# A change to a kernel

A Trainium2 kernel in Tile. Each change is traced through the code before it is run; then its result is given, and at the end why.

## The inputs

From the reference program:

~~~python
D_MODEL = 1024
BATCH = 1
SEQ = 256
DEPTH = 1
CHUNK = 64
N_HEADS_A = 4
HEAD_DIM_A = 64
WIDTH_A = N_HEADS_A * 2 * HEAD_DIM_A
Q_BLOCK = 128
N_HEADS_B = 8
HEAD_DIM_B = 64
WIDTH_B = N_HEADS_B * HEAD_DIM_B
N_PREV_CHUNKS = 8
REL_CLIP = 128
IN_COLS = 3 * WIDTH_A + 3 * WIDTH_B + 2 * D_MODEL
N_EXPERTS = 32
TOP_K = 4
D_FF = 1024
SWIGLU_ALPHA = 1.702
SWIGLU_LIMIT = 7.0
EXPERT_BLOCK = 128
DEEPNORM_ALPHA = (2 * DEPTH) ** 0.25
DEEPNORM_BETA = (8 * DEPTH) ** -0.25
LN_EPS = 1e-5
DEPTH_2 = 2
CONV_DIM = D_MODEL // 2
CONV_WIDTH = 3
HG_HEADS = 4
HG_DK = 128
HG_DV = (D_MODEL // 2) // HG_HEADS
HG_FDIM = HG_HEADS * HG_DK
HG_WIDTH = HG_HEADS * HG_DV
SB_HEADS = 16
SB_HEAD_DIM = D_MODEL // SB_HEADS
SB_WIDTH = SB_HEADS * SB_HEAD_DIM
D_FF_2 = 4 * D_MODEL
N_EVEN = (DEPTH_2 + 1) // 2
N_ODD = DEPTH_2 // 2
AB_IN = 3 * CONV_DIM + 2 * HG_FDIM + 2 * HG_WIDTH
AB_MIX = CONV_DIM + HG_WIDTH
EPS = 1e-6
_drawn_inputs = setup_inputs
def setup_inputs(seed=0):
    out = dict(first_inputs(seed))
    for name, value in second_inputs(seed + 1).items():
        if name != "x":
            out[name + "_2"] = value
    return out
def setup_inputs(seed=0):
    import zlib
    import numpy as np
    out = dict(_drawn_inputs(seed))
    spreads = {}
    factors = {'b_gate': 8.0,
     'lambda_q1': 24.707,
     'lambda_k1': 3.845,
     'lambda_q2': 4.682,
     'lambda_k2': 6.963,
     'subln_w': 5.234,
     'rel_bias': 8.0,
     'w_branch_b': 2.9,
     'b_router': 8.0,
     'b_exp_in': 8.0,
     'b_exp_out': 8.0,
     'norm_mix_2': 4.687,
     'norm_mlp_2': 23.16,
     'hg_norm_2': 64.0,
     'lb_logits_2': 7.597,
     'q_norm_2': 200.0,
     'k_norm_2': 200.0,
     'w_qkv_2': 8.0,
     'w_out_c_2': 8.0}
    for name, (base, spread) in spreads.items():
        noise = np.random.default_rng([zlib.crc32(name.encode()), seed]).standard_normal(out[name].shape)
        drawn = base * np.exp(spread * noise) if base else spread * noise
        out[name] = __import__('jax').numpy.asarray(drawn.astype(out[name].dtype))
    for name, factor in factors.items():
        out[name] = (out[name] * factor).astype(out[name].dtype)
    return out
~~~

## The kernel

This version passes the check below. Parts that the changes do not touch are left out, as marked.

~~~python
import math
from contextlib import ExitStack
import concourse.bass as bass
import concourse.tile as tile
from concourse import mybir
from concourse.bass import ds
from concourse._compat import with_exitstack
F32 = mybir.dt.float32
F32R = mybir.dt.float32r
I32 = mybir.dt.int32
U32 = mybir.dt.uint32
AF = mybir.ActivationFunctionType
ALU = mybir.AluOpType
AX = mybir.AxisListType
ET = mybir.EngineType
NE = 32
CAP = 64
ALPHA = 2.0 ** 0.25
LAM_INIT = 0.8 - 0.6 * math.exp(0.0)
NEG = -1.0e30
class Fill:
    def __init__(self):
        self.q = []
        self.rate = 1.0
        self.due = 0.0
    def add(self, g):
        self.q.append(g)
    def tick(self):
        self.due += self.rate
        while self.due >= 1.0:
            self.due -= 1.0
            self.one()
    def one(self):
        while self.q:
            try:
                next(self.q[0])
                return True
            except StopIteration:
                self.q.pop(0)
        return False
    def drain(self):
        while self.one():
            pass
        self.due = 0.0
class Spare:
    def __init__(self, first, second):
        self.first, self.second = first, second
    def __getitem__(self, key):
        _, r, c = key
        if r == 0:
            return self.first[:, c]
        q = c.start // 1024
        return self.second[q][:, c.start - 1024 * q:c.stop - 1024 * q]
# ... lines 54 to 60 left out
):
    nc = tc.nc
    V, S, G, T = nc.vector, nc.scalar, nc.gpsimd, nc.tensor
    PSUM = bass.MemoryType.PSUM
    const = ctx.enter_context(tc.tile_pool(name="const", bufs=1))
    act = ctx.enter_context(tc.tile_pool(name="act", bufs=1))
    ring = ctx.enter_context(tc.tile_pool(name="ring", bufs=3))
    wsp = ctx.enter_context(tc.tile_pool(name="wsp", bufs=2))
    t2 = ctx.enter_context(tc.tile_pool(name="t2", bufs=8))
    accp = ctx.enter_context(tc.tile_pool(name="accp", bufs=5))
    sm = ctx.enter_context(tc.tile_pool(name="sm", bufs=10))
    pp = ctx.enter_context(tc.tile_pool(name="pp", bufs=4, space=PSUM))
    dram = ctx.enter_context(tc.tile_pool(name="dram", bufs=1, space=bass.MemoryType.DRAM))
    def bank(name="bank", tag="b"):
        return pp.tile([128, 512], F32, tag=tag, name=name)
    def tmp(name, n=512, dt=F32):
        return t2.tile([128, 512], dt, tag="t", name=name)[:, :n]
    def small(name, n=32):
        return sm.tile([128, 64], F32, tag="m", name=name)[:, :n]
    def bc_rows(src, n):
        return bass.AP(tensor=src.tensor, offset=src.offset, ap=[[0, 128], [1, n]])
    def rows_of(src, n, w=128):
        return bass.AP(tensor=src.tensor, offset=src.offset, ap=[[w, n], [1, w]])
# ... lines 84 to 87 left out
    x_tm = act.tile([128, 2, 1024], F32, name="x_tm")
    h1 = act.tile([128, 2, 1024], F32, name="h1")
    bcs = act.tile([128, 2, 1024], F32, name="bcs")
# ... lines 91 to 94 left out
    ident = const.tile([128, 128], F32, name="ident")
# ... lines 96 to 98 left out
    def wload(src, shape_str, pool=None, parts=1, pin=False, **kw):
        s = (pool or ring).tile([128, 4096], F32, tag="w", name="w")
        n = 1
        for d in src.shape[1:]:
            n *= d
        view = s[:, 0:n].rearrange(shape_str, **kw)
        k = src.shape[1] // parts
        for i in range(parts):
            ins = nc.sync.dma_start(view[:, i * k:(i + 1) * k], src[:, i * k:(i + 1) * k])
            mark["SP"] = ins.ins
            if pin:
                keep(ins)
        return view
    def wcols(w, c0, ncol, k0=0, kc=8, pool=None, parts=1, pin=False):
        return wload(w[k0 * 128:(k0 + kc) * 128, c0:c0 + ncol].rearrange("(k p) n -> p k n", p=128),
                     "p (k n) -> p k n", k=kc, pool=pool, parts=parts, pin=pin)
# ... lines 115 to 119 left out
    raw1, raw2, rb = [accp.tile([128, 512], F32, tag="a", name=n) for n in ("raw1", "raw2", "rb")]
# ... lines 121 to 135 left out
    zero = const.tile([128, 1], F32, name="zero")
    V.memset(zero, 0.0)
    mhalf = const.tile([128, 1], F32, name="mhalf")
    V.memset(mhalf, -0.5)
    def rsqrt(dst, src, eps, scale=1.0):
        n = dst.shape[1]
        v, y, u = small("rsq_v", n), small("rsq_y", n), small("rsq_u", n)
        V.tensor_scalar(v, src, scale, eps, op0=ALU.mult, op1=ALU.add)
        V.tensor_scalar(u.bitcast(I32), v.bitcast(I32), 1, None, op0=ALU.arith_shift_right)
        V.tensor_scalar(y.bitcast(I32), u.bitcast(I32), -1.0, 1597463007.0, op0=ALU.mult, op1=ALU.add)
        for i in range(3):
            V.tensor_tensor(u, y, y, op=ALU.mult)
            V.scalar_tensor_tensor(u, v, -0.5, u, op0=ALU.mult, op1=ALU.mult)
            V.scalar_tensor_tensor(dst if i == 2 else y, u, 1.5, y, op0=ALU.add, op1=ALU.mult)
    def rsqrt_g(dst, src, eps, scale=1.0):
        n = dst.shape[1]
        v = small("rsq_v", n)
        V.tensor_scalar(v, src, scale, eps, op0=ALU.mult, op1=ALU.add)
        mark["G"] = G.tensor_tensor(dst, v, mhalf.to_broadcast([128, n]), op=ALU.pow).ins
    def stats(src, t, mv, name):
        st = small(name + "st", 12).rearrange("p (a k) -> p a k", a=2)
        for a in range(2):
            V.bn_stats(st[:, a, :], src[:, a * 512:(a + 1) * 512])
        return V.bn_aggr(mv[:, t, :], st).ins
    def split(hi, lo, src):
        mark["S"] = S.copy(hi, src).ins
        mark["V"] = V.tensor_tensor(lo, src, hi.bitcast(F32), op=ALU.subtract).ins
        return mark["V"]
    def two(a, c):
        return a[:, c:c + 2, :].rearrange("p a t -> p (a t)")
    def fm(src, evac, name, c0=0, n=8, tag="b"):
        for c in range(c0, c0 + n, 2):
            p = bank(name, tag)
            for t in range(2):
                for cc in range(2):
                    T.transpose(p[:, cc * 256 + t * 128:cc * 256 + (t + 1) * 128], src(t, c + cc), ident)
            last = evac(c, p)
            if c == c0:
                mark["first"] = last
        return last
    def evac_affine(xh, xl, g, b, keep=None):
        def f(c, p):
            v = tmp("aff") if keep is None else two(keep, c)
            S.activation(v[:, 0:256], p[:, 0:256], AF.Identity, bias=b[:, c:c + 1], scale=g[:, c:c + 1])
            V.tensor_scalar(v[:, 256:512], p[:, 256:512], g[:, c + 1:c + 2], b[:, c + 1:c + 2],
                            op0=ALU.mult, op1=ALU.add)
            if xh is not None:
                return split(two(xh, c), two(xl, c), v)
        return f
    hold, ready, deferred = [], [], []
    def wsplit(ws, k, n0):
        if ready:
            return ready.pop(0)
        wh = wsp.tile([128, 2, 512], F32R, tag="wh", name="wh")
        wl = wsp.tile([128, 2, 512], F32R, tag="wl", name="wl")
        with ExitStack() as held:
            for ins in hold.pop(0) if hold else ():
                held.enter_context(tc.issue_after(ins))
            split(wh, wl, ws[:, k:k + 2, n0:n0 + 512])
        return wh, wl
    def gemm_a(xh, xl, wk, outs, first=True, last=True):
        n = len(wk)
        for i in range(0, n, 2):
            ws, k, n0, _ = wk[i]
# ... lines 200 to 229 left out
    def whole(ws, n0=0, ks=range(8)):
        return [(ws, k, n0, k) for k in ks]
    def gemm_wide(ah, al, tiles, outs, side=iter(()), done=lambda n, t: None, cut=False):
        for i, (ws, c) in enumerate(tiles):
            if i == len(tiles) - 1:
                gemm_tail(ah, al, ws, c, outs, first=i == 0, done=done, cut=cut)
                return
            for n in range(2):
                gemm_a(ah, al, [(ws, k, 512 * n, c + k) for k in range(4)], outs[n], first=i == 0, last=False)
            next(side, None)
            fill.drain()
    def pieces(n, t, split=True):
        return [slice(0, 256), slice(256, 512)] if split and n == 1 and t == 1 else [slice(0, 512)]
# ... lines 243 to 262 left out
    def banks(name):
        return [bank(name, "g") for _ in range(2)]
    st1 = ExitStack()
    st2 = ExitStack()
    ring2 = st2.enter_context(tc.tile_pool(name="ring2", bufs=4, reuse_waits="tile"))
    ring3 = st2.enter_context(tc.tile_pool(name="ring3", bufs=1, reuse_waits="tile"))
    p1 = st1.enter_context(tc.tile_pool(name="p1", bufs=1))
    bias_b0 = p1.tile([128, 5, 256], F32, name="bias")
    xhl = ring2.tile([128, 2, 8, 256], F32R, tag="w", name="xhl")
    ohl = ring2.tile([128, 2, 2, 4, 256], F32R, tag="w", name="ohl")
    qk = ring2.tile([128, 4096], F32, tag="w", name="qk")
    vab = ring2.tile([128, 4096], F32, tag="w", name="vab")
    wa_t1 = ring3.tile([128, 2, 4, 512], F32, tag="w", name="wa")
# ... lines 276 to 278 left out
    def bias_b(h):
        return bias_b0[:, h] if h < 5 else bias_b1[:, h - 5]
# ... lines 281 to 292 left out
    vT0 = const.tile([128, 16], F32, name="vT0")
# ... lines 294 to 299 left out
    def spread(*srcs, eng=nc.sync):
        for i, v in enumerate(srcs):
            n = 2048 // len(srcs)
            eng.dma_start(bflat[:, i * n:(i + 1) * n], bc_rows(v, n))
    slot_i = const.tile([128, 64], F32, name="slot_i")
    G.iota(slot_i, pattern=[[1, 64]], base=0, channel_multiplier=0, allow_small_or_imprecise_dtypes=True)
    def qk_block(ws, i):
        o = banks("qkp")
        end = gemm_b(xh, xl, ws, 0, o)
        for m in range(2):
            dst = two(qkT[:, i], 2 * m)
            if i % 2 == 0:
                moved = S.activation(dst, o[m], AF.Copy, scale=0.125)
            else:
                moved = S.copy(dst, o[m])
        return end, moved.ins
    def v_block(ws, dst):
        o = banks("vp")
        gemm_a(xh, xl, whole(ws), o)
        for t in range(2):
            S.copy(dst[:, t], o[t])
# ... lines 321 to 323 left out
    with tc.issue_after(first_end):
        vT = const.tile([128, 128], F32, name="vT")
# ... lines 326 to 328 left out
        abT = const.tile([128, 96], F32, name="abT")
# ... lines 330 to 333 left out
    with tc.issue_after(after_v):
# ... lines 335 to 337 left out
        extd = dram.tile([8, 384], F32, name="extd")
# ... lines 339 to 342 left out
    with tc.issue_after(after_v), tc.issue_after(after_s):
        u_lt = const.tile([128, 128], F32, name="u_lt")
        V.tensor_scalar(u_lt, jp[:, 0:128], 0.0, None, op0=ALU.is_gt)
        ones = const.tile([128, 128], F32, name="ones")
# ... lines 347 to 351 left out
    with tc.issue_after(after_v), tc.issue_after(first_move):
        lam = const.tile([128, 1], F32, name="lam")
# ... lines 354 to 359 left out
        sub8 = const.tile([128, 1], F32, name="sub8")
        V.tensor_scalar(sub8, vT[:, 100:101], 1.0 - LAM_INIT, None, op0=ALU.mult)
    rtoe = h1.rearrange("p t n -> p (t n)").rearrange("p (h k) -> p h k", h=8)
    def softmax_pair(s, ps, bias_aps, nk, l, slope=1.0):
        for c in range(2):
            V.scalar_tensor_tensor(s[:, c, :nk], bias_aps[c], slope, ps[c][:, :nk], op0=ALU.mult, op1=ALU.add)
        m = small("smx", 2)
        V.tensor_reduce(m, s[:, :, :nk], axis=AX.X, op=ALU.max)
        nm_ = small("nm", 2)
        V.tensor_scalar(nm_, m, -1.0, None, op0=ALU.mult)
        for c in range(2):
            S.activation(s[:, c, :nk], s[:, c, :nk], AF.Exp, bias=nm_[:, c:c + 1], accum_out=l[:, c:c + 1])
    def scores(a, h, t):
        nk = 128 * (t + 1)
        ps = []
        for c in range(2):
            p = bank("sc")
            T.matmul(p[:, :nk], qkT[64 * c:64 * c + 64, a, h, t * 128:(t + 1) * 128],
                     qkT[64 * c:64 * c + 64, a + 1, h, 0:nk], start=True, stop=True)
            ps.append(p)
        return nk, ps
    def chain_a():
        ss = [small("ss", 4) for _ in range(2)]
        units = [(t, h) for t in range(2) for h in range(4)]
        held = {}
# ... lines 385 to 397 left out
        def second(u):
            t, h = u
            s = held.pop(u)
            p = bank("aT")
            for kt in range(t + 1):
                T.transpose(p[:, kt * 128:(kt + 1) * 128], s[:, 0, kt * 128:(kt + 1) * 128], ident)
            aT = tmp("aT", 256)
            S.copy(aT[:, :128 * (t + 1)], p[:, :128 * (t + 1)])
            held[u] = s, aT
        def third(u):
            t, h = u
            s, aT = held.pop(u)
            o = bank("oa")
            for kt in range(t + 1):
                T.matmul(o[:, 0:128], aT[:, kt * 128:(kt + 1) * 128], vA[:, kt, h * 128:(h + 1) * 128],
                         start=kt == 0, stop=kt == t)
            V.tensor_copy(oA[:, t, h * 128:(h + 1) * 128], o[:, 0:128])
            S.activation(s[:, 1, 0:128], o[:, 0:128], AF.Square, accum_out=ss[t][:, h:h + 1])
        def fin(t):
            r4 = small("r4", 4)
            rsqrt(r4, ss[t], 1e-5, 1.0 / 128.0)
            o3 = oA[:, t].rearrange("p (h d) -> p h d", h=4)
            V.tensor_tensor(o3, o3, r4[:, :, None].to_broadcast([128, 4, 128]), op=ALU.mult)
            p = bank("oaT")
            for h in range(4):
                T.transpose(p[:, h * 128:(h + 1) * 128], oA[:, t, h * 128:(h + 1) * 128], ident)
            v = tmp("oaS")
            V.tensor_scalar(v, p, sub8, None, op0=ALU.mult)
            split(ohl[:, 0, 0, :, t * 128:(t + 1) * 128], ohl[:, 0, 1, :, t * 128:(t + 1) * 128],
                  v.rearrange("p (h q) -> p h q", h=4))
        for i in range(len(units) + 2):
            if i < len(units):
                first(units[i])
                yield
            if 0 < i <= len(units):
                second(units[i - 1])
            if i > 1:
# ... lines 435 to 440 left out
    def chain_b():
        pT, held = {}, {}
        def first(j, t):
            nk, ps = scores(2, j, t)
            s = tmp("sB").rearrange("p (c k) -> p c k", c=2)
            l, r = small("l", 2), small("r", 2)
            softmax_pair(s, ps, [bias_b(2 * j + c)[:, 256 - nk:256] for c in range(2)], nk, l)
            V.reciprocal(r, l)
            for c in range(2):
                V.tensor_scalar(s[:, c, :nk], s[:, c, :nk], r[:, c:c + 1], None, op0=ALU.mult)
            held[j, t] = s
# ... lines 452 to 464 left out
        def third(j, t):
            if t:
                o = bank("ob")
                for c in range(2):
                    h = 2 * j + c
                    T.matmul(o[64 * c:64 * c + 64, 0:256], vB[:, 0, h * 64:(h + 1) * 64], pT[j][c][:, 0, :],
                             start=True, stop=False)
                    T.matmul(o[64 * c:64 * c + 64, 128:256], vB[:, 1, h * 64:(h + 1) * 64], pT[j][c][:, 1, 128:256],
                             start=False, stop=True)
                split(ohl[:, 1, 0, j, :], ohl[:, 1, 1, j, :], o[:, 0:256])
        units = [(j, t) for j in range(4) for t in range(2)]
        for i in range(len(units) + 2):
            if i < len(units):
                first(*units[i])
                yield
            if 0 < i <= len(units):
                second(*units[i - 1])
            if i > 1:
                third(*units[i - 2])
            yield
    silu_c = const.tile([128, 8], F32, name="silu_c")
    qsel = const.tile([128, 1], F32, name="qsel")
    V.tensor_reduce(qsel, ident[:, 0:128:32], axis=AX.X, op=ALU.add)
    modT = [const.tile([128, 48], F32, name=f"modT{l}") for l in range(2)]
    scl = [const.tile([128, 2, 8], F32, name=f"scl{l}") for l in range(2)]
    def ada_pool(pool, kp=4):
        return [lambda i: pool.tile([128, kp, 512], F32, tag="wa", name="wa"), True, kp]
    ada_ring = [lambda i: wa_t1[:, i], True, 4]
    pending = []
    def ada(items, late=True):
        def finish(l, j, acc, tag):
            v, hf = divmod(j, 2)
            p = bank("ada", tag)
            c = 8 * v + 4 * hf
            for q in range(4):
                T.matmul(p[:, q:q + 1], acc[:, q * 128:(q + 1) * 128], qsel, start=q == 0, stop=q == 3,
                         skip_group_check=True)
            V.tensor_tensor(modT[l][:, c:c + 4], p[:, 0:4], abT[:, 48 * l + c:48 * l + c + 4], op=ALU.add)
            if v in (1, 4) and hf:
                i = v // 3
                V.scalar_tensor_tensor(scl[l][:, i, :], modT[l][:, 8 * v:8 * v + 8], 1.0,
                                       vT[:, 32 + 16 * i + 8 * l:40 + 16 * i + 8 * l], op0=ALU.add, op1=ALU.mult)
        def flush(h):
            if h[1] // 2 in (2, 5):
                pending.append(h)
            else:
                finish(*h)
        def load(l, j, i, pin=False):
            w = ada_ring[0](i)
            r = 128 * ada_ring[2]
            ins = nc.gpsimd.dma_start(w, ada_w_2[l, r * i:r * (i + 1), 512 * j:512 * (j + 1)]
                                      .rearrange("(k p) n -> p k n", p=128))
            if pin:
                keep(ins)
            return w
        held, got = [], None
        for n, (l, j, tag) in enumerate(items):
            if len(held) > 2:
                flush(held.pop(0))
            if late and n == len(items) - 1:
                while held:
                    flush(held.pop(0))
                yield
            if got is None:
                got = [load(l, j, i, True) for i in range(2)]
                yield
            kp = ada_ring[2]
            nxt = []
            pa = bank("adp", tag)
            for i in range(8 // kp):
                for r in range(kp):
                    k = kp * i + r
                    q = 32 * (k % 4)
                    T.matmul(pa[q:q + 32, :], silu_c[:, k:k + 1].to_broadcast([128, 32]), got[i][:, r, :],
                             start=k < 4, stop=k >= 4, skip_group_check=True)
                if i + 2 < 8 // kp:
                    got.append(load(l, j, i + 2))
                elif ada_ring[1] and n + 1 < len(items):
                    nxt.append(load(*items[n + 1][0:2], i + 2 - 8 // kp))
            acc = accp.tile([128, 512], F32, tag="a", name="adacc")
            S.copy(acc, pa)
            got = nxt or None
            held.append((l, j, acc, tag))
            yield
# ... lines 549 to 551 left out
    def finish_rows(last=False):
        if last:
            late_rows.extend(gate_row(*h) for h in drain(iter(())))
        while late_rows:
            late_rows.pop(0)()
    def gate_cols(j):
        return gate[:, j // 6, 512 * (j % 2):512 * (j % 2) + 512]
    def gate_row(l, j, acc, tag):
        p = bank("ada", tag)
        g = gate_cols(j)
        keep(T.matmul(p, qsel.to_broadcast([128, 128]), acc, start=True, stop=True))
        return lambda: V.tensor_tensor(g, g, p, op=ALU.add)
    def drain_into(side):
        for _ in side:
            pass
    def drain(side):
        drain_into(side)
        taken = list(pending)
        pending.clear()
        return taken
# ... lines 572 to 596 left out
    rr = const.tile([128, 2, 32], F32, name="rr")
    gw = const.tile([128, 2, 32], F32, name="gw")
    cnt = const.tile([128, 32], F32, name="cnt")
    wr = const.tile([128, 8, 32], F32, name="wr")
    brt = const.tile([128, 32], F32, name="brt")
# ... lines 602 to 638 left out
    def evac_plain(c, p):
        split(two(xh, c), two(xl, c), p)
    fm(lambda t, c: mg[:, t, c * 128:(c + 1) * 128], evac_plain, "mT")
    wo = [wcols(w_out[0], 0, 1024, k0=4 * i, kc=4, pool=ring, pin=True) for i in range(2)]
    spread(ln1_g, ln1_b)
    o = [banks("wo") for _ in range(2)]
    def join(n, t):
        V.scalar_tensor_tensor(x_tm[:, t, 512 * n:512 * (n + 1)], x_tm[:, t, 512 * n:512 * (n + 1)], ALPHA, o[n][t],
                               op0=ALU.mult, op1=ALU.add)
# ... lines 648 to 650 left out
    i8 = const.tile([128, 2, 8], U32, name="i8")
    f8 = small("f8", 16).rearrange("p (t k) -> p t k", t=2)
    Mr = const.tile([128, 2, 32], F32R, name="M")
    M = Mr.bitcast(F32)
# ... lines 655 to 658 left out
    bi = accp.tile([128, 512], F32, tag="a", name="bi")
    keep(nc.sync.dma_start(bi, b_exp_in[0].rearrange("e (q n) -> (e q) n", q=4)))
    first_acc = [(bank("pg", "g"), bank("pu", "g")) for _ in range(2)]
    def expert_bias(p, oh, q, pin=lambda i: i, halves=(0, 1)):
        for hv in halves:
            pin(T.matmul(p[64 * hv:64 * hv + 64, :], oh[:, q + hv:q + hv + 1].to_broadcast([128, 64]), bi,
                         start=True, stop=False))
    def first_bias(e, i, halves=(0, 1)):
        expert_bias(first_acc[e][i], ident[:, 4 * e:4 * e + 4], 2 * i, keep, halves)
    pl = bank("lg")
    h1T = [tmp("h1T") for _ in range(4)]
    mv = small("ln1mv", 4).rearrange("p (t k) -> p t k", t=2)
    rs = small("ln1r", 2)
    for t in range(2):
        stats(x_tm[:, t], t, mv, "ln1")
        rsqrt_g(rs[:, t:t + 1], mv[:, t, 1:2], 1e-5)
        normed = V.tensor_scalar(x_tm[:, t], x_tm[:, t], mv[:, t, 0:1], rs[:, t:t + 1], op0=ALU.subtract, op1=ALU.mult).ins
    first_bias(0, 0)
    for t in range(2):
        for hf in range(2):
            p = bank("h1T")
            for c in range(4):
                keep(T.transpose(p[:, c * 128:(c + 1) * 128], x_tm[:, t, (4 * hf + c) * 128:(4 * hf + c + 1) * 128],
                                 ident))
            if hf:
                S.copy(h1T[2 * t + 1], p)
            else:
                V.tensor_copy(h1T[2 * t], p)
        if t == 0:
            with tc.issue_after(normed):
                V.tensor_tensor(h1[:, 0], x_tm[:, 0], bcs[:, 0], op=ALU.mult)
        for k in range(8):
            keep(T.matmul(pl[:, 32 * t:32 * t + 32], h1T[2 * t + k // 4][:, (k % 4) * 128:(k % 4 + 1) * 128], wr[:, k, :], start=k == 0,
                          stop=k == 7, skip_group_check=True))
        V.tensor_tensor(lg[:, t], pl[:, 32 * t:32 * t + 32], brt, op=ALU.add)
        V.max(m8[:, t], lg[:, t])
        V.max_index(i8[:, t], m8[:, t], lg[:, t])
        V.tensor_copy(f8[:, t], i8[:, t])
        V.tensor_scalar(Mr[:, t], slot_i[:, 0:32], f8[:, t, 0:1], None, op0=ALU.is_equal)
        for j in range(1, 4):
            V.scalar_tensor_tensor(Mr[:, t], slot_i[:, 0:32], f8[:, t, j:j + 1], M[:, t],
                                   op0=ALU.is_equal, op1=ALU.add)
    with tc.issue_after(mark["G"]):
        G.tensor_tensor(h1[:, 1], x_tm[:, 1], bcs[:, 0], op=ALU.mult)
        for t in (1, 0):
            G.tensor_tensor(h1[:, t], h1[:, t], bcs[:, 1], op=ALU.add)
    first_bias(0, 1)
    first_bias(1, 0)
    pr = bank("rank")
    keep(T.matmul(pr[:, 0:64], ur, Mr.rearrange("p t e -> p (t e)"), start=True, stop=False, skip_group_check=True))
    keep(T.matmul(pr[:, 32:64], onr, Mr[:, 0], start=False, stop=False, skip_group_check=True))
    keep(T.matmul(pr[:, 64:96], onr, Mr[:, 0], start=False, stop=False, skip_group_check=True))
    keep(T.matmul(pr[:, 64:96], onr, Mr[:, 1], start=False, stop=True, skip_group_check=True))
    V.scalar_tensor_tensor(rr, pr[:, 0:64].rearrange("p (t e) -> p t e", t=2), 1.0, M, op0=ALU.add, op1=ALU.mult)
    V.tensor_scalar(rr, rr, -1.0, None, op0=ALU.add)
    first_bias(1, 1)
    V.tensor_copy(cnt, pr[:, 64:96])
    st1.close()
    bo = []
    def load_bo():
        for n in range(2):
            bo.append(accp.tile([128, 512], F32, tag="a", name="bo")[0:32])
            nc.gpsimd.dma_start(bo[n], b_exp_out[0, :, 512 * n:512 * (n + 1)])
    n_tile = [0]
    def w_exp(e, only2=False):
        wi = w_exp_in[0, e] if isinstance(e, int) else w_exp_in[0, ds(e, 1)].rearrange("o k n -> (o k) n")
        wo_ = w_exp_out[0, e] if isinstance(e, int) else w_exp_out[0, ds(e, 1)].rearrange("o k n -> (o k) n")
        def pick():
            if only2:
                return ring2
            m = n_tile[0]
            n_tile[0] += 1
            return (ring2, ring, ring2, ring2, ring, ring3, ring, ring2)[m % 8] if m < 119 else (
                ring, ring, ring, ring2, ring2, ring3, ring2, ring2)[(m + 1) % 8]
        def tin(i):
            return wload(wi[i * 256:(i + 1) * 256, :].rearrange("(p r) n -> p r n", r=2), "p (r n) -> p r n", r=2,
                         pool=pick(), pin=not only2 and n_tile[0] <= 8,
                         parts=2 if isinstance(e, int) and e == NE - 1 and i > 1 else 1)
        def tout(i):
            return wload(wo_[i * 512:(i + 1) * 512, :].rearrange("(p r) n -> p r n", r=4), "p (r n) -> p r n", r=4,
                         pool=pick(), pin=not only2 and n_tile[0] <= 8,
                         parts=4 if isinstance(e, int) and e == NE - 1 and i == 1 else 1)
        def spare():
            src = wi[512:768, :].rearrange("(p r) n -> p r n", r=2)
            a = x_tm.rearrange("p t n -> p (t n)")
            b = [wsp.tile([128, 1024], F32, tag="wl", name="ws") for _ in range(2)]
            keep(nc.sync.dma_start(a, src[:, 0]))
            for q in range(2):
                keep(nc.sync.dma_start(b[q], src[:, 1, 1024 * q:1024 * (q + 1)]))
            return Spare(a, b)
        if isinstance(e, int) and e == 1:
            return [lambda: tin(0), lambda: tin(1), spare, lambda: tin(3)] + [lambda i=i: tout(i) for i in range(2)]
        return [lambda i=i: tin(i) for i in range(4)] + [lambda i=i: tout(i) for i in range(2)]
    def w_all(ld):
        w = [f() for f in ld]
        return w[0:4], w[4:6]
    def gather(rank_aps, pin=lambda i: i):
        n = len(rank_aps)
        xg = wsp.tile([128, 8, 128], F32, tag="wh", name="xg")
        sel = tmp("sel", 256).rearrange("p (t s) -> p t s", t=2)
        for t in range(2):
            for a in range(n):
                mark["sel"] = V.tensor_scalar(sel[:, t, a * 64:(a + 1) * 64], slot_i, rank_aps[a][:, t:t + 1], None,
                                              op0=ALU.is_equal).ins
        w = 64 * n
        for hf in range(2):
            p = bank("xg")
            for kc in range(4):
                i, r = divmod(4 * hf + kc, 2)
                for t in range(2):
                    pin(T.matmul(p[:, kc * 128:kc * 128 + w], h1[:, t, 256 * i + r:256 * (i + 1):2], sel[:, t, 0:w],
                                 start=t == 0, stop=t == 1))
            S.copy(xg[:, 4 * hf:4 * hf + 4, 0:w], p.rearrange("p (k s) -> p k s", k=4)[:, :, 0:w])
        return xg
    def spread_sel(rank_ap, gate_ap):
        sd = tmp("sd", 256).rearrange("p (t s) -> p t s", t=2)
        for t in range(2):
            for d_ in range(2):
                V.tensor_scalar(sd[:, t, d_ * 64:(d_ + 1) * 64], slot_i, rank_ap[:, t:t + 1], gate_ap[:, t:t + 1],
                                op0=ALU.is_equal, op1=ALU.mult)
        p2_ = bank("sT")
        for t in range(2):
            T.transpose(p2_[:, t * 128:(t + 1) * 128], sd[:, t], ident)
        sT = tmp("sTs", 256)
        S.copy(sT, p2_[:, 0:256])
        return sT
    def expert(xg, a, sel_, oh, tin, tout, mid=None, acc=None, sums=None, ahead=None):
        sT = sel_()
        pg_, pu_ = acc or (bank("pg", "g"), bank("pu", "g"))
        if acc is None:
            expert_bias(pg_, oh, 0)
            expert_bias(pu_, oh, 2)
        for i in range(4):
            for r, p, b0 in ((0, pg_, 0), (0, pu_, 1024), (1, pg_, 0), (1, pu_, 1024)) if i < 3 else (
                    (0, pg_, 0), (1, pg_, 0), (0, pu_, 1024), (1, pu_, 1024)):
                for hv in range(2):
                    up = T.matmul(p[64 * hv:64 * hv + 64, :], xg[:, 2 * i + r, a * 64:(a + 1) * 64],
                                  tin[i][:, r, b0 + hv * 512:b0 + (hv + 1) * 512], start=False, stop=i == 3 and r == 1)
            if i == 0:
                mark["up"] = up.ins
# ... lines 799 to 802 left out
        def take_sum(t, after):
            if sums is not None:
                with tc.issue_after(after):
                    for j in range(2):
                        p = bank("pc", "bg"[t])
                        T.matmul(p, ident, facc[:, t, j * 512:(j + 1) * 512], start=True, stop=False)
                        sums[t, j] = p
# ... lines 810 to 826 left out
        py = bank("py")
        for i in range(2):
            for r in range(4):
                for j in range(2):
                    T.matmul(py[64 * j:64 * j + 64, :], aT[:, r * 128 + i * 64:r * 128 + (i + 1) * 64],
                             tout[i][:, r, j * 512:(j + 1) * 512], start=i == 0 and r == 0, stop=i == 1 and r == 3)
        ys = tmp("ys")
        S.copy(ys, py)
        for t in range(2):
            pc = []
            for j in range(2):
                p = sums[t, j] if sums else bank("pc")
                T.matmul(p, sT[64 * j:64 * j + 64, t * 128:(t + 1) * 128], ys[64 * j:64 * j + 64, :],
                         start=not sums, stop=True)
                pc.append(p)
            for j in range(0 if sums else 2):
                f = facc[:, t, j * 512:(j + 1) * 512]
                V.tensor_tensor(f, f, pc[j], op=ALU.add)
    xg = gather([rr[:, :, 0]], keep)
    first_sel = mark["sel"]
    nm = small("nmx", 2)
# ... lines 848 to 858 left out
    def facc_init():
        next(ada0, None)
        with tc.issue_after(first_sel):
            for t in range(2):
                V.tensor_scalar(facc[:, t], h1[:, t], ALPHA, None, op0=ALU.mult)
    def ln2_rows():
        for i, v in enumerate((ln2_g, ln2_b)):
            for n in range(2):
                row = tmp("row")[0:1]
                nc.gpsimd.dma_start(row, rows_of(v[0:1, 512 * n:512 * (n + 1)], 1, 512))
                p = bank("row")
                T.matmul(p, ones[0:1, :], row, start=True, stop=True)
                S.copy(x_tm[:, i, 512 * n:512 * (n + 1)], p)
    def out_bias():
        pg = bank("gT")
        for t in range(2):
            T.transpose(pg[0:32, t * 128:(t + 1) * 128], gw[:, t], ident)
        gT = tmp("gTs", 256)
        V.tensor_copy(gT[0:32], pg[0:32, 0:256])
        for t in range(2):
            for n in range(2):
                p = bank("fi")
                T.matmul(p, gT[0:32, t * 128:(t + 1) * 128], bo[n], start=True, stop=True)
                f = facc[:, t, n * 512:(n + 1) * 512]
                V.tensor_tensor(f, f, p, op=ALU.add)
    tab = const.tile([128, 2, 16], F32, name="tab")
    ti = const.tile([128, 20], I32, name="ti")
    row_f = const.tile([128, 1], F32, name="row_f")
    lbl = const.tile([128, 2, 4], F32, name="lbl")
    late = ctx.enter_context(tc.tile_pool(name="late", bufs=1, side="right"))
    u_gt = late.tile([128, 128], F32R, name="u_gt")
    zmask = late.tile([128, 128], F32R, name="zmask")
    st_m = ExitStack()
    masks = st_m.enter_context(tc.tile_pool(name="mask", bufs=1, side="right")).tile([128, 5, 128], I32, name="masks")
    def later_consts():
        G.iota(row_f, pattern=[[1, 1]], base=0, channel_multiplier=1, allow_small_or_imprecise_dtypes=True)
        nb = small("nb", 32)
        V.tensor_scalar(nb, cnt, float(CAP), None, op0=ALU.is_gt)
        for m in (2, 3):
            V.scalar_tensor_tensor(nb, cnt, float(m * CAP), nb, op0=ALU.is_gt, op1=ALU.add)
        cum = small("cum", 32)
        V.tensor_tensor_scan(cum, ones[:, 0:32], nb, 0.0, op0=ALU.mult, op1=ALU.add)
        pre = small("pre", 32)
        V.tensor_tensor(pre, cum, nb, op=ALU.subtract)
        ia = tmp("ia").rearrange("p (j e) -> p j e", j=16)
        ib = tmp("ib").rearrange("p (j e) -> p j e", j=16)
        jb = slot_i[:, 0:16, None].to_broadcast([128, 16, 32])
        V.tensor_tensor(ia, jb, pre[:, None, :].to_broadcast([128, 16, 32]), op=ALU.is_ge)
        V.tensor_tensor(ib, jb, cum[:, None, :].to_broadcast([128, 16, 32]), op=ALU.is_lt)
        V.tensor_tensor(ia, ia, ib, op=ALU.mult)
        V.tensor_tensor(ib, ia, slot_i[:, None, 0:32].to_broadcast([128, 16, 32]), op=ALU.mult)
        V.tensor_reduce(tab[:, 0], ib, axis=AX.X, op=ALU.add)
        V.tensor_tensor(ib, ia, pre[:, None, :].to_broadcast([128, 16, 32]), op=ALU.mult)
        V.tensor_reduce(tab[:, 1], ib, axis=AX.X, op=ALU.add)
        V.tensor_tensor(tab[:, 1], slot_i[:, 0:16], tab[:, 1], op=ALU.subtract)
        V.tensor_scalar(tab[:, 1], tab[:, 1], 1.0, float(CAP), op0=ALU.add, op1=ALU.mult)
        V.tensor_copy(ti[:, 0:16], tab[:, 0])
        V.tensor_copy(ti[:, 16:17], cum[:, 31:32])
        jp2 = tmp("jp2", 128, I32)
        G.iota(jp2, pattern=[[1, 128]], base=0, channel_multiplier=-1)
        V.tensor_scalar(u_gt, jp2, 0.0, None, op0=ALU.is_lt)
        V.tensor_scalar(zmask, jp2, 0.0, NEG, op0=ALU.is_le, op1=ALU.mult)
        col = tmp("col", 128, I32)
        G.iota(col, pattern=[[1, 128]], base=0, channel_multiplier=0)
        row_i = small("row_i", 1).bitcast(I32)
        G.iota(row_i, pattern=[[1, 1]], base=0, channel_multiplier=1)
        for i, sh in enumerate((4, 3, 2, 1, 0)):
            ci, ri = tmp("ci", 128, I32), small("ri", 1).bitcast(I32)
            V.tensor_scalar(ci, col, sh, None, op0=ALU.arith_shift_right)
            V.tensor_scalar(ri, row_i, sh, None, op0=ALU.arith_shift_right)
            rf = small("rf", 1)
            V.tensor_copy(rf, ri)
            V.tensor_scalar(masks[:, i, :], ci, rf, None, op0=ALU.is_equal)
        for i in range(4):
            V.tensor_tensor(masks[:, i, :], masks[:, i, :], masks[:, i + 1, :], op=ALU.subtract)
            V.tensor_tensor(masks[:, i, :], masks[:, i, :], u_lt, op=ALU.mult)
        lb = small("lb", 12).rearrange("p (a c) -> p a c", a=3)
        lmx = small("lmx", 4)
        lt = vT[:, 88:100].rearrange("p (a c) -> p a c", a=3)
        V.tensor_tensor(lmx, lt[:, 0], lt[:, 1], op=ALU.max)
        V.tensor_tensor(lmx, lmx, lt[:, 2], op=ALU.max)
        V.tensor_tensor(lb, lt, lmx[:, None, :].to_broadcast([128, 3, 4]), op=ALU.subtract)
        S.activation(lb, lb, AF.Exp)
        lsum = small("lsum", 4)
        V.tensor_tensor(lsum, lb[:, 0], lb[:, 1], op=ALU.add)
        V.tensor_tensor(lsum, lsum, lb[:, 2], op=ALU.add)
        V.reciprocal(lsum, lsum)
        V.tensor_tensor(lbl[:, 0], lb[:, 0], lsum, op=ALU.mult)
        V.tensor_scalar(lbl[:, 1], lbl[:, 0], -1.0, 1.0, op0=ALU.mult, op1=ALU.add)
    sums, xg1 = {}, []
    def after_first():
        with tc.issue_after(mark["up"]):
            xg1.append(gather([rr[:, :, 1]]))
        facc_init()
    last_acc, last_sel = [], []
    def before_last():
        ee = NE - 1
        with tc.issue_after(mark["ups"]):
            last_acc.extend([bank("pg", "g"), bank("pu", "g")])
            for i in range(2):
                expert_bias(last_acc[i], ident[:, 4 * ee:4 * ee + 4], 2 * i)
            last_sel.append(spread_sel(rr[:, :, ee], gw[:, :, ee]))
    def pairs_of(e0, e1, xg, got=None):
        for e in range(e0, e1, 2):
            nxt = None
            for a in range(2):
                ee = e + a
                ld = w_exp(ee)
                if got is not None:
                    w = got + [f() for f in ld[3:]]
                    got = None
                    tin, tout = w[0:4], w[4:6]
                else:
                    tin, tout = w_all(ld)
                if ee == 1:
                    xg = xg1.pop()
                mid = {0: after_first, 2: load_bo, 4: ln2_rows, 6: out_bias}.get(ee)
                acc = first_acc[ee] if ee < 2 else last_acc if ee == NE - 1 else None
                expert(xg, a if e else 0, last_sel.pop if ee == NE - 1 else lambda: spread_sel(rr[:, :, ee], gw[:, :, ee]),
                       ident[:, 4 * ee:4 * ee + 4], tin, tout, mid, acc, sums if ee == NE - 1 else None,
                       before_last if ee == NE - 2 else None)
                if a == 0 and e + 2 < NE:
                    with tc.issue_after(mark["up"]):
                        nxt = gather([rr[:, :, e + 2 + b] for b in range(2)])
            xg = nxt
            if e == 0:
                later_consts()
        return xg
    xg = pairs_of(0, 20, xg)
    got = [f() for f in w_exp(20)[0:3]]
    with tc.issue_after(mark["SP"]):
        n_over = nc.values_load(ti[0:1, 16:17], min_val=0, max_val=15)
    with tc.For_i(0, n_over, 1) as it:
        eo = nc.values_load(ti[0:1, ds(it, 1)], engines=(ET.SP,), min_val=0, max_val=NE - 1)
        cur = small("cur", 2)
        V.tensor_copy(cur, tab[:, :, ds(it, 1)].rearrange("p a o -> p (a o)"))
        oh = small("oh", 32)
        V.tensor_scalar(oh, slot_i[:, 0:32], cur[:, 0:1], None, op0=ALU.is_equal)
        e4, ohc = small("e4", 4), small("ohc", 4)
        V.tensor_scalar(e4[:, 0:1], cur[:, 0:1], 4.0, None, op0=ALU.mult)
        V.tensor_scalar(e4, slot_i[:, 0:4], e4[:, 0:1], None, op0=ALU.add)
        V.tensor_scalar(ohc, e4, row_f, None, op0=ALU.is_equal)
        sel2 = small("sel2", 64).rearrange("p (t e) -> p t e", t=2)
        rk, gk = small("rk", 2), small("gk", 2)
        for src, dst in ((rr, rk), (gw, gk)):
            V.tensor_tensor(sel2, src, oh[:, None, :].to_broadcast([128, 2, 32]), op=ALU.mult)
            V.tensor_reduce(dst, sel2, axis=AX.X, op=ALU.add)
        V.tensor_scalar(rk, rk, cur[:, 1:2], None, op0=ALU.subtract)
        xo = gather([rk])
        tin, tout = w_all(w_exp(eo, only2=True))
        expert(xo, 0, lambda: spread_sel(rk, gk), ohc, tin, tout)
    pairs_of(20, NE, xg, got)
    w_ahead = [wcols(w_in_ab_2[0], 2048, 512), wcols(w_in_ab_2[0], 1536, 512), wcols(w_in_ab_2[0], 2560, 512)]
    st2.close()
    xr = facc
    st3 = ExitStack()
    p3 = st3.enter_context(tc.tile_pool(name="p3", bufs=1, reuse_waits="tile"))
    xhl = p3.tile([128, 2, 8, 256], F32R, name="xhl3")
    xh, xl = xhl[:, 0], xhl[:, 1]
    def norm_fm(l, i, ws, side, tag="b", rtag="g", order=((0, 0), (0, 1), (1, 0), (1, 1)),
                early=False):
        ss = small("nss", 6).rearrange("p (t n) -> p t n", t=2)
        rs, v = small("nrs", 2), small("nv", 2)
        ps = [bank("nT", tag) for _ in range(4)]
        pb, rb = bank("rb", rtag), tmp("rb", 256)
        sp = [[wsp.tile([128, 2, 512], F32R, tag=w, name=w) for w in ("wh", "wl")] for _ in range(2)]
        ready.extend(sp)
        gates = drain(iter(()))
        rows = []
        if early:
            for q in range(2):
                keep(S.copy(sp[q][0], ws[:, 2 * q:2 * q + 2, 0:512]))
            rows.append(gate_row(*gates.pop(0)))
        for n, t in order:
            if (n, t) == order[2] and not early:
                keep(S.copy(sp[0][0], ws[:, 0:2, 0:512]))
            for cs in pieces(n, t, not early):
                cols = slice(n * 512 + cs.start, n * 512 + cs.stop)
                q = n + (cs.start > 0)
                keep(S.activation(h1[:, t, cols], xr[:, t, cols], AF.Square, scale=1.0 / 32.0,
                                  accum_out=ss[:, t, q:q + 1]))
        if not early:
            keep(S.copy(sp[1][0], ws[:, 2:4, 0:512]))
        for n, t in order:
            for c in range(4 * n, 4 * n + 4):
                keep(T.transpose(ps[c // 2][:, (c % 2) * 256 + t * 128:(c % 2) * 256 + (t + 1) * 128],
                                 xr[:, t, c * 128:(c + 1) * 128], ident))
        for t in range(2):
            nv = V.scalar_tensor_tensor(v[:, t:t + 1], ss[:, t, 0:1], 1e-6, ss[:, t, 1:2], op0=ALU.add, op1=ALU.add)
            if t == 1 and not early:
                nv = V.tensor_tensor(v[:, t:t + 1], v[:, t:t + 1], ss[:, t, 2:3], op=ALU.add)
            last = G.tensor_tensor(rs[:, t:t + 1], v[:, t:t + 1], mhalf, op=ALU.pow)
# ... lines 1051 to 1065 left out
        def col(a, c):
            return a[:, c:c + 1]
# ... lines 1068 to 1076 left out
    def resid(o, t, n, i, store=False):
        for cs in pieces(n, t):
            cols = slice(512 * n + cs.start, 512 * n + cs.stop)
            y = tmp("res")[:, 0:cs.stop - cs.start]
            V.tensor_tensor(y, o[:, cs], gate[:, i, cols], op=ALU.mult)
            xa = xr[:, t, cols]
            mark["x"] = V.tensor_tensor(xa, xa, y, op=ALU.add).ins
            if store:
                nc.sync.dma_start(out[0, t * 128:(t + 1) * 128, cols], xa)
    def mlp(l, last, w_first, items, then=lambda side: None):
        with tc.tile_pool(name="pm", bufs=2, reuse_waits="tile") as pm, tc.tile_pool(name="ram", bufs=2, reuse_waits="tile") as ram:
            ada_ring[:] = ada_pool(ram)
            acc = [[bank("acc") for _ in range(2)] for _ in range(2)]
            def up(f):
# ... lines 1091 to 1095 left out
                hh = pm.tile([128, 2, 4, 256], F32R, tag="hh", name="hh")
# ... lines 1097 to 1118 left out
    p4 = st.enter_context(tc.tile_pool(name="p4", bufs=1, reuse_waits="tile"))
    hq, hk, hb, hE, hM = [p4.tile([128, 4, 256], F32, name=f"fq{i}") for i in range(5)]
    yhl = p4.tile([128, 2, 8, 256], F32R, name="yhl")
    yh, yl = yhl[:, 0], yhl[:, 1]
    vv, sg_ = h1[:, 0].rearrange("p (t n) -> p t n", t=2), h1[:, 1].rearrange("p (t n) -> p t n", t=2)
    AT = p4.tile([128, 2, 4, 128], F32, name="AT")
    A01 = p4.tile([128, 4, 128], F32, name="A01")
    uu = p4.tile([128, 4, 258], F32, name="uu")
    cvs = [p4.tile([128, 512], F32, name=f"cv{m}") for m in range(2)]
    mv = small("ln2mv", 4).rearrange("p (t k) -> p t k", t=2)
    rs = small("ln2r", 2)
    def centre(t):
        for n in range(2):
            cols = slice(512 * n, 512 * (n + 1))
            V.scalar_tensor_tensor(xr[:, t, cols], sums[t, n], mv[:, t, 0:1], x_tm[:, 0, cols], op0=ALU.subtract,
                                   op1=ALU.mult)
# ... lines 1135 to 1147 left out
    ada_ring[:] = ada_pool(st.enter_context(tc.tile_pool(name="ra4", bufs=2, reuse_waits="tile")))
# ... lines 1149 to 1170 left out
    def flat(a):
        return a.rearrange("p h t -> p (h t)")
    def pairs(t, lhs, rhs):
        p = bank("lv")
        for h in range(4):
            T.matmul(p[:, h * 128:(h + 1) * 128], lhs[:, h, t * 128:(t + 1) * 128],
                     rhs[:, h, t * 128:(t + 1) * 128], start=True, stop=True)
        return p.rearrange("p (h t) -> p h t", h=4)
    def upper(a, sz):
        return a.rearrange("p (n s) -> p n s", s=sz)[:, :, sz // 2:]
# ... lines 1181 to 1257 left out
    def hg_cols(c0, name, w=None, wide=False):
        w = wcols(w_in_ab_2[0], c0, 512) if w is None else w
        o = banks(name)
        if wide:
            gemm_a(xh, xl, whole(w), o)
        else:
            gemm_b(xh, xl, w, 0, o)
        return o
# ... lines 1266 to 1300 left out
    def proj_out(l, ah, al, w, order, side):
        tiles = [(wcols(w, 0, 1024, k0=4 * i, kc=4), 4 * i) for i in order]
        o = [banks("po") for _ in range(2)]
        gemm_wide(ah, al, tiles, o, side, lambda n, t: resid(o[n][t], t, n, 0), cut=True)
        w_first = wcols(mlp_w1_2[l], 0, 512)
        norm_fm(l, 1, w_first, side)
        return w_first
    def second_norm(side):
        w = [wcols(w_qkv_2[0], 1024 * i, 512) for i in range(2)]
        norm_fm(1, 0, w[0], side, "g", "b")
        return w
# ... lines 1312 to 1316 left out
    p5 = st.enter_context(tc.tile_pool(name="p5", bufs=1, reuse_waits="tile"))
    vv = h1
    qk5 = p5.tile([128, 2, 2, 512], F32, name="qk5")
    qkT5 = p5.tile([128, 2, 8, 256], F32, name="qkT5")
    ohl5 = p5.tile([128, 2, 8, 256], F32R, name="ohl5")
    io = st_m.enter_context(tc.tile_pool(name="io", bufs=1, side="right")).tile([128, 2, 128], F32R, name="io")
# ... lines 1323 to 1325 left out
    zp = st.enter_context(tc.tile_pool(name="zp", bufs=2, reuse_waits="tile"))
    ada_ring[:] = ada_pool(st.enter_context(tc.tile_pool(name="ra5", bufs=2)), 2)
    ada1 = ada([(1, j, "g" if j > 9 else "b") for j in (7, 8, 9, 10, 11)])
    next(ada1, None)
    def qk_half(i, hf):
        wq = wcols(w_qkv_2[0], 1024 * i + 512 * hf, 512) if hf else w_first[i]
        o = banks("qk5")
        gemm_a(xh, xl, whole(wq), o)
        finish_rows(i == 0 and hf == 1)
        def evac():
            for t in range(2):
                S.copy(qk5[:, i, t], o[t])
                sq = tmp("sq")
                S.activation(sq, o[t], AF.Square)
                V.tensor_reduce(ss5[hf][:, i, t], sq.rearrange("p (h d) -> p h d", h=8), axis=AX.X, op=ALU.add)
        deferred.append(evac)
    def v_half(hf):
        wv = wcols(w_qkv_2[0], 2048 + 512 * hf, 512)
        o = banks("v5")
        gemm_a(xh, xl, whole(wv), o)
        for t in range(2):
            S.copy(vv[:, t, 512 * hf:512 * (hf + 1)], o[t])
    ss5 = [small("ss5", 32).rearrange("p (i t h) -> p i t h", i=2, t=2) for _ in range(2)]
    def chain_s(hf):
# ... lines 1350 to 1361 left out
            def ev(c, p, i=i):
                V.tensor_scalar(two(qkT5[:, i], 4 * hf + c), p, vT[:, 101 + i:102 + i],
                                0.125 if i == 0 else 1.0, op0=ALU.mult, op1=ALU.mult)
            fm(lambda t, c, i=i: qk5[:, i, t, c * 128:(c + 1) * 128], ev, "qkT5", n=4)
            yield
        held = {}
        def first(c):
            Z = zp.tile([128, 2, 384], F32, tag="Z", name="Z")
            E = zp.tile([128, 2, 384], F32, tag="E", name="E")
            L = zp.tile([128, 2, 384], F32, tag="L", name="L")
# ... lines 1372 to 1388 left out
            Lh, Ll = [zp.tile([128, 2, 384], F32R, tag=n[0], name=n) for n in ("Eh", "Ll")]
            split(Lh, Ll, L)
            held[c] = Z, (Lh, Ll)
        def second(c):
            Z, Ls = held[c]
            p0, p1 = [bank("pl").rearrange("p (a k) -> p a k", a=2) for _ in range(2)]
            p1 = p1[:, :, 0:128]
            for i, l in enumerate(Ls):
                T.matmul(p0, u_gt, l[:, :, 0:256], start=i == 0, stop=False, skip_group_check=True)
                T.matmul(p0[:, :, 128:256], ones_r, l[:, :, 256:384], start=False, stop=i == 1, skip_group_check=True)
                T.matmul(p1, u_gt, l[:, :, 256:384], start=i == 0, stop=i == 1, skip_group_check=True)
            V.tensor_tensor(Z[:, :, 0:256], Z[:, :, 0:256], p0, op=ALU.subtract)
            V.tensor_tensor(Z[:, :, 256:384], Z[:, :, 256:384], p1, op=ALU.subtract)
            S.activation(Z, Z, AF.Exp)
        def third(c):
            Z, _ = held.pop(c)
            po = bank("po5")
            for a in range(2):
                h = 2 * c + a
                T.matmul(po[64 * a:64 * a + 64, 0:256], vv[:, 0, h * 64:(h + 1) * 64], Z[:, a, 0:256],
                         start=True, stop=False)
                T.matmul(po[64 * a:64 * a + 64, 128:256], vv[:, 1, h * 64:(h + 1) * 64], Z[:, a, 256:384],
                         start=False, stop=True)
            split(ohl5[:, 0, c], ohl5[:, 1, c], po[:, 0:256])
# ... lines 1413 to 1442 left out
_INS = ['x', 'ln_in_g', 'ln_in_b', 'w_in', 'b_gate', 'lambda_q1', 'lambda_k1', 'lambda_q2', 'lambda_k2',
# ... lines 1444 to 1447 left out
_OUTS = [((1, 256, 1024), 'float32')]
def kernel(**inputs):
# ... lines 1450 to 1456 left out
    for name in _INS:
        a = _np.ascontiguousarray(inputs[name])
        arrays[f"in_{name}_dram"] = a
        args.append(nc.dram_tensor(f"in_{name}_dram", a.shape, _mybir.dt.from_np(a.dtype), kind="ExternalInput").ap())
    for i, (shape, dtype) in enumerate(_OUTS):
        dt = _mybir.dt.from_np(_np.dtype(dtype))
        args.append(nc.dram_tensor(f"out_{i}_dram", shape, dt, kind="ExternalOutput").ap())
# ... lines 1464 to 1468 left out
~~~

## The check

Each version is built for the chip and then run in the instruction-level simulator with its race detector on. The run must end, and the outputs must be finite and agree with the reference within bounds. A version can fail by a data race, a semaphore race, a deadlock, NaN or inf, wrong values, a read of memory that it has not written, or a refusal by the build. The simulator fills memory that was never written with NaN and refuses most reads of bytes that still belong to an earlier tile. Tile gives a tile its slot at its first write; tiles of one tag take their slots in the order in which the code first writes them, while other ready work may be reordered; a deadlock over slots is found when the kernel is built.

## Change 1, to the kernel above

~~~diff
--- before.py
+++ after.py
@@ -725,11 +725,11 @@
         wo_ = w_exp_out[0, e] if isinstance(e, int) else w_exp_out[0, ds(e, 1)].rearrange("o k n -> (o k) n")
         def pick():
             if only2:
-                return ring2
+                return ring3
             m = n_tile[0]
             n_tile[0] += 1
-            return (ring2, ring, ring2, ring2, ring, ring3, ring, ring2)[m % 8] if m < 119 else (
-                ring, ring, ring, ring2, ring2, ring3, ring2, ring2)[(m + 1) % 8]
+            return ((ring2, ring, ring2, ring2, ring, ring3, ring, ring2) if m < 16 else
+                    (ring2, ring, ring2, ring2, ring, ring2, ring, ring3))[m % 8]
         def tin(i):
             return wload(wi[i * 256:(i + 1) * 256, :].rearrange("(p r) n -> p r n", r=2), "p (r n) -> p r n", r=2,
                          pool=pick(), pin=not only2 and n_tile[0] <= 8,
@@ -958,18 +958,16 @@
             for i in range(2):
                 expert_bias(last_acc[i], ident[:, 4 * ee:4 * ee + 4], 2 * i)
             last_sel.append(spread_sel(rr[:, :, ee], gw[:, :, ee]))
-    def pairs_of(e0, e1, xg, got=None):
+    def pairs_of(e0, e1, xg, got=()):
+        got = list(got)
         for e in range(e0, e1, 2):
             nxt = None
             for a in range(2):
                 ee = e + a
-                ld = w_exp(ee)
-                if got is not None:
-                    w = got + [f() for f in ld[3:]]
-                    got = None
-                    tin, tout = w[0:4], w[4:6]
-                else:
-                    tin, tout = w_all(ld)
+                w = got[0:6]
+                got = got[6:]
+                w = w + [f() for f in w_exp(ee)[len(w):]]
+                tin, tout = w[0:4], w[4:6]
                 if ee == 1:
                     xg = xg1.pop()
                 mid = {0: after_first, 2: load_bo, 4: ln2_rows, 6: out_bias}.get(ee)
@@ -985,7 +983,7 @@
                 later_consts()
         return xg
     xg = pairs_of(0, 20, xg)
-    got = [f() for f in w_exp(20)[0:3]]
+    got = [f() for f in w_exp(20) + w_exp(21)[0:1]]
     with tc.issue_after(mark["SP"]):
         n_over = nc.values_load(ti[0:1, 16:17], min_val=0, max_val=15)
     with tc.For_i(0, n_over, 1) as it:
~~~

### Trace

1. The diff, hunk by hunk.
 - `pick()`, `only2` branch: overflow-loop weight tiles move from `ring2` (bufs=4) to `ring3` (bufs=1), tag "w".
 - `pick()`, normal branch: the tables change. Below m=16 the old first table stays; from m=16 on, index m % 8 into `(ring2, ring, ring2, ring2, ring, ring2, ring, ring3)`. The old switch at 119 and its `(m + 1) % 8` go.
 - `pairs_of`: `got` becomes a list that can span two experts.
 - `got`: 7 tiles loaded before the loop (all six of expert 20, the first of expert 21) instead of 3.
 No PSUM bank, semaphore or tile shape changes. Every weight tile made by `wload` is still [128, 4096] F32.

2. List handling in `pairs_of`. In the first call `got=()`, so w is empty and `w_exp(ee)[0:]` loads all six. For ee=1 the list is two `tin`, `spare`, `tin(3)`, two `tout`: six entries, and `w[0:4]`, `w[4:6]` split as `w_all` did. In the second call ee=20 takes `got[0:6]` and `w_exp(20)[6:]` is empty. For ee=21, w has one entry and `w_exp(21)[1:]` gives five more, `tin(1)` onward. ee=22 starts empty. Each name reaches the right expert's data; this hunk is sound.

3. Where is `n_tile` when the preload begins? Each `tin` and `tout` calls `pick()` once; `spare()` never does. Expert 0 uses m=0..5. Expert 1 makes five calls, m=6..10. Expert 2 uses 11..16, and expert k uses 11+6(k-2) onward, so expert 19 uses 113..118. The preload therefore starts at m=119. The old constant agrees: `m < 119` ends exactly there, and `(119+1) % 8` = 0, 1, 2 gave the three preloads `ring, ring, ring`.

4. Table change at m=16. m=13 takes ring3 (index 5), m=14 ring, m=15 ring2; then m=16 ring2, 17 ring, 18 and 19 ring2, 20 ring, 21 ring2, 22 ring, 23 ring3. Does ring2 overfill? Its users run 8, 10, 11, 15, 16, 18, 19, 21. Tile 16 reuses the slot of tile 8, in expert 1, while 16 is expert 2's last tile. Tile 21 (expert 3) reuses that of 16 or an earlier release. Each reused slot belongs to a tile whose readers come earlier in the code, so the first twenty experts can proceed. ring3's 13 to 23 likewise: 13 is expert 2's, read long before. No cycle here.

5. The preload by new index, m=119..125:
 - 119 % 8 = 7: ring3 (expert 20, `tin(0)`)
 - 120, index 0: ring2
 - 121, index 1: ring
 - 122, index 2: ring2
 - 123, index 3: ring2
 - 124, index 4: ring
 - 125, index 5: ring2 (expert 21, `tin(0)`)
 So ring3 holds one of one, ring2 four of four, ring two of three. Each can be filled: ring2's previous four users are m=112, 114, 115 and 117, all of experts 18 and 19, read by matmuls ahead of the loop; ring3's previous user is m=111, expert 18's. The seven tiles would have missed ring3 had the count begun at 120 (indices 0..6), but expert 1's `spare` makes it 119.

6. What does the loop ask for? `w_all(w_exp(eo, only2=True))` calls four `tin` and two `tout`, and each `pick()` returns `ring3`. Taken alone, six tiles through one slot would be served in turn: `tin[0]` is read by the i=0 matmuls, then freed for `tin[1]`, and so on. The printed matmuls read tiles in the load order, so self-sequencing closes that concern.

7. Can the first of those six get the slot? ring3's only slot is held by tile m=119, whose first write is the preload DMA before the loop. Its readers are the expert 20 matmuls, `tin[i][:, r, ...]` with i=0, called from `pairs_of(20, NE, xg, got)`, which stands after the `For_i`. Its release depends on all its accessors, hence on work after the loop.

8. Might the order bend to avoid this?
 - Could the m=119 tile be first written after the loop's tiles? Tiles of one tag are first written in code order, and m=119 is ahead. In addition `with tc.issue_after(mark["SP"])` queues the read of `n_over` behind the last preload DMA, and the loop's trip count needs that read.
 - Could expert 20's matmuls move ahead of the loop? Their outputs `pg_` and `pu_` are tiles of PSUM tag "g", and so are the loop body's, which are first written earlier in the code. Expert 20's output add also shares `facc` with the loop body's `V.tensor_tensor(f, f, pc[j], op=ALU.add)`, which holds back that add, not the `tin` matmuls ahead of it. The release lies beyond the loop.
 - Could a loop that runs zero times excuse it? `n_over` is a runtime value with max_val=15, so the body's instructions and slots exist in the build whatever the data.

9. So the loop's first ring3 tile waits for a release that can come only after the loop, and the loop must end before the release. That is a circular wait over a single slot. The slot allocator meets it while scheduling, so no simulation is reached.

10. Other places, briefly. `w_ahead` and later pools draw on slots after expert 31, untouched by the diff. SBUF totals do not move, since no bufs or tile size changes. The operands of the new loads are the same `nc.sync.dma_start` views into [128, 4096] F32 tiles, legal as HWDGE copies. The interior of `expert` is partly left out, but the printed `tin` reads are enough for the finding.

11. Forecast. One fault was found, certain on every schedule: preload tile m=119 takes `ring3`'s only slot across the overflow loop, whose every weight tile is drawn from `ring3`. Races or wrong values would come only after a completed build. A deadlock over slots, found at build time, is expected.

Verdict before the run: it deadlocks (chance of passing: 4 in 100).

### Result

The version deadlocked.

~~~text
DeadlockException: Deadlock detected!
Tile w_4880 (needed by I-4817, BassTileLoopBlock from kernel.py::989) is waiting for a slot of tag 'w' (without tag= or offset=, a tile's tag is its name) of pool 'ring3' (bufs=1); all of that tag's slots are held by w_4789.
Tile w_5110 (needed by I-5111, InstDMACopy from kernel.py::107) is waiting for a slot of tag 'w' (without tag= or offset=, a tile's tag is its name) of pool 'ring2' (bufs=4); all of that tag's slots are held by w_4791, w_4795, w_4797, w_4801.
Tile w_5112 (needed by I-5113, InstDMACopy from kernel.py::107) is waiting for a slot of tag 'w' (without tag= or offset=, a tile's tag is its name) of pool 'ring' (bufs=3); all of that tag's slots are held by w_4793, w_4799, w_5106.
If the tiles on a line above must be live at the same time, raise bufs= for their tag or give some of them another tag.
  line 1462, in kernel: with _tile.TileContext(nc) as tc:
~~~

## Trying a fix

Steps 5 and 7 to 9 found it: `w_4789` is preload tile m=119, and the loop block's `w_4880` waits for `ring3`'s slot. The `ring2` and `ring` lines queue behind it. Rotating the new table one place keeps all seven preloads and `ring3` for the loop.

~~~diff
--- before.py
+++ after.py
@@ -730,5 +730,5 @@
             n_tile[0] += 1
             return ((ring2, ring, ring2, ring2, ring, ring3, ring, ring2) if m < 16 else
-                    (ring2, ring, ring2, ring2, ring, ring2, ring, ring3))[m % 8]
+                    (ring, ring2, ring2, ring, ring2, ring, ring3, ring2))[m % 8]
         def tin(i):
             return wload(wi[i * 256:(i + 1) * 256, :].rearrange("(p r) n -> p r n", r=2), "p (r n) -> p r n", r=2,
~~~

Tiles 119 to 125 now take `ring2, ring, ring2, ring2, ring, ring2, ring`: exactly four and three slots. `ring3`'s last user before the loop is m=118, read by expert 19, and its next is m=126, loaded after the loop. Space is unchanged. The remaining risk is that six loop tiles through one slot, or the full rings across the loop, hide a second fault; in-order reads make that unlikely. Chance of passing: 85 in 100.

The patched version passed the check.

The run confirms that the build ends with all seven preloads kept and the loop on `ring3`; it passed the check, though the patched version was not run on a chip. The patch cures the fault for the check. It gives up no preload, only the change's own placement from m=16 on. The `pairs_of` hunk passed together with the rest, so no run tested it alone.

## Why change 1 failed

A slot frees only when every accessor of its tile is done. A tile that is loaded before a dynamic loop and can be read only after it therefore takes its slot away from the whole loop body. The rule is Tile's own, and the message shows its effect. Before the change the preloads and the loop drew on different pools: three preloads filled `ring`, and the loop took its tiles from `ring2`, which held none of them.

On a chip. The build stops while the instructions are being ordered, so no program exists and nothing reaches a chip.

The trace in hindsight. Step 5 decided it with step 3's count of 119, and step 7 closed the cycle by placing the only readers after the loop. Step 4 is loose at "reuses that of 16 or an earlier release": with `ring2` users 15, 16, 18, 19, 21 and four slots, tile 21 follows tile 15. The patched version bears out step 6: six loop tiles can share one `ring3` slot. It also passes with step 2's list hunk in place. No second fault showed.

To carry over. When tiles are preloaded across a dynamic loop, count the picker's index at the first preload, special cases such as `spare` included, and check that the preloaded tiles that can be read only after the loop leave free, in every pool and tag that the loop body draws from, the slots that the body needs. In a one-buffer tag that the body draws from, they may take none.
